# A change to a kernel

A Trainium2 kernel in Tile. Each change is traced through the code before it is run; then its result is given, and at the end why.

## The inputs

From the reference program:

~~~python
D_MODEL = 1024
BATCH = 1
SEQ = 256
DEPTH = 2
GRID_W = 64
CTX_LEN = 256
N_MIXERS = 2
N_LRU_LAYERS = (DEPTH + N_MIXERS - 1) // N_MIXERS
N_ATTN_LAYERS = DEPTH // N_MIXERS
D_RNN = D_MODEL
N_LRU_BLOCKS = 8
LRU_BLOCK = D_RNN // N_LRU_BLOCKS
CONV_W = 4
LRU_C = 8.0
HEAD_DIM = 64
N_HEADS = D_MODEL // HEAD_DIM
N_KV_HEADS = 4
KV_GROUP = N_HEADS // N_KV_HEADS
ROPE_THETA = 10000.0
Q_BLOCK = 128
N_EXPERTS = 16
N_EXPERT_GROUPS = 4
EXPERTS_PER_GROUP = N_EXPERTS // N_EXPERT_GROUPS
TOP_K = 2
EXPERT_FF = 512
N_MOD = 6
EPS = 1e-6
kernel_name = "hybrid_rglru_gqa_grouped_moe_dit"
~~~

The reference program's inputs, by name, type and shape:

~~~text
x: float32 [1, 256, 1024]
c: float32 [1, 1024]
ctx: float32 [1, 256, 1024]
c_ctx: float32 [1024]
ada_w: float32 [2, 1024, 6144]
ada_b: float32 [2, 6144]
norm_mix_w: float32 [2, 1024]
norm_ffn_w: float32 [2, 1024]
lru_in_w: float32 [1, 1024, 2048]
lru_conv_w: float32 [1, 4, 1024]
lru_conv_b: float32 [1, 1024]
lru_gate_a_w: float32 [1, 2, 8, 128, 128]
lru_gate_a_b: float32 [1, 2, 1024]
lru_gate_x_w: float32 [1, 2, 8, 128, 128]
lru_gate_x_b: float32 [1, 2, 1024]
lru_lambda: float32 [1, 2, 1024]
lru_out_w: float32 [1, 1024, 1024]
attn_qkv_w: float32 [1, 1024, 1536]
attn_q_norm_w: float32 [1, 64]
attn_k_norm_w: float32 [1, 64]
attn_o_w: float32 [1, 1024, 1024]
router_w: float32 [1024, 16]
router_b: float32 [16]
moe_w1: float32 [2, 16, 1024, 512]
moe_w3: float32 [2, 16, 1024, 512]
moe_w2: float32 [2, 16, 512, 1024]
~~~

## The kernel

This version passes the check below. Parts that the changes do not touch are left out, as marked.

~~~python
import itertools
from contextlib import ExitStack
import concourse.bass as bass
import concourse.tile as tile
from concourse import mybir
from concourse._compat import with_exitstack
F32 = mybir.dt.float32
F32R = mybir.dt.float32r
BF16 = mybir.dt.bfloat16
I32 = mybir.dt.int32
AF = mybir.ActivationFunctionType
ALU = mybir.AluOpType
AX = mybir.AxisListType
ET = mybir.EngineType
D = 1024
NK = 8
E = 16
FF = 512
EPS = 1e-6
NW = 7
WX = 2
AHEAD = 4
FAR = 8192
LEAD = 4
QT = 8
NV = 5
EARLY = [[(0, 4), (0, 5)], [(0, 6), (0, 7)], [(0, 8), (0, 9)], [(1, 0), (1, 1)], [(1, 2), (1, 3)], [(1, 4), (1, 5)],
         [(0, 10), (0, 11)], []]
LATE = [sum(EARLY[0:3], []), sum(EARLY[3:8], [])]
FILL = [[(1, 6), (1, 7)], [(1, 8), (1, 9)], [(1, 10), (1, 11)]]
FIRST = 4
ORDERS = [[0, 11, 1, 10, 2, 9, 3, 8, 4, 7, 5, 6], [0, 6, 1, 7, 2, 8, 3, 9, 4, 10, 5, 11]]
C_ID, C_LT, C_IO, C_D2 = 0, 128, 256, 512
C_COS, C_SIN = 768, 896
C_LM = 1024
C_P = 1040
C_J = 1041
C_CG = 1044
C_E = 1108
C_KEY = 1124
C_RANK = 1140
C_N = 1172
@with_exitstack
def hybrid_kernel(ctx: ExitStack, tc: tile.TileContext, x, c, ctxt, c_ctx, ada_w, ada_b, norm_mix_w, norm_ffn_w,
# ... lines 45 to 48 left out
    PSUM = bass.MemoryType.PSUM
    cp = ctx.enter_context(tc.tile_pool(reuse_waits="tile", name="const", bufs=1))
    wp = ctx.enter_context(tc.tile_pool(reuse_waits="tile", name="weights", bufs=NW))
    banks = {}
    def open_banks(name):
        banks["ctx"] = ExitStack()
        banks["pool"] = banks["ctx"].enter_context(tc.tile_pool(reuse_waits="tile", name=name, bufs=8, space=PSUM))
    open_banks("psum0")
    dp = ctx.enter_context(tc.tile_pool(reuse_waits="tile", name="dram", bufs=1, space=bass.MemoryType.DRAM))
    def bank(name="bank"):
        return banks["pool"].tile([128, 512], F32, tag="bank", name=name)
    def show(name, ap):
        if dbg is not None and name in dbg:
            nc.gpsimd.dma_start(dbg[name], ap)
    jobs = []
    live = {}
    state = {"sent": 0, "held": 0}
    counts, wanted, issued = {}, {}, []
    def kview(w, n0, n1):
        return w[:, n0:n1].rearrange("(k p) f -> p k f", p=128)
    def add_job(key, parts):
        jobs.append((key, parts))
    def send(pool=wp):
        if state["sent"] >= len(jobs):
            return
        key, parts = jobs[state["sent"]]
        state["sent"] += 1
        t = pool.tile([128, 4096], F32, tag="w", name="w")
        kw = {}
        if key[0] in ("w1", "w2", "w3") and key[2] >= FIRST:
            i, k = key[1:]
            if (i, k) not in wanted:
                cnk, eok = counts[i]
                wanted[i, k] = (nc.values_load(cnk[0:1, k:k + 1], engines=[ET.SP], min_val=0, max_val=512),
                                nc.values_load(eok[0:1, k:k + 1], engines=[ET.SP], min_val=0, max_val=E - 1))
            kw["cond"] = wanted[i, k][0] > 0
            parts = [(0, 4096, parts(wanted[i, k][1]))]
        for lo, hi, src in parts:
            dst = t[:, lo:hi]
            nd = len(src.shape)
            if nd == 3:
                dst = dst.rearrange("p (a b) -> p a b", a=src.shape[1])
            if nd == 3:
                m = src.shape[1] // 2
                pieces = [(dst[:, :m], src[:, :m]), (dst[:, m:], src[:, m:])]
            for d1, s1 in pieces:
                ins = nc.sync.dma_start(d1, s1, **kw)
                if state.get("after") is not None and state["held"] < AHEAD:
                    state["held"] += 1
                    tc.add_manual_dep(ins.ins, state["after"].ins.name, mybir.DependencyInfo(
                        mybir.DependencyClass.Sync, mybir.DependencyReason.DATA), reason="reads before loads")
                if len(issued) >= AHEAD:
                    tc.add_manual_dep(ins.ins, issued[-AHEAD].ins.name, mybir.DependencyInfo(
                        mybir.DependencyClass.Sync, mybir.DependencyReason.DATA), reason="few loads in flight")
                issued.append(ins)
        live[key] = t, pool
    def take(key):
        return live[key][0]
    def done(key, more=True):
        pool = live.pop(key)[1]
        if more:
            send(pool)
    def mm3(pb, wh, wl, xh, xl, start, stop):
        nc.tensor.matmul(pb, wh, xh, start=start, stop=False, skip_group_check=True)
        nc.tensor.matmul(pb, wh, xl, start=False, stop=False, skip_group_check=True)
        nc.tensor.matmul(pb, wl, xh, start=False, stop=stop, skip_group_check=True)
    def ada_job(i, n):
        add_job(("ada", i, n), [(0, 4096, kview(ada_w[i], n * 512, n * 512 + 512))])
# ... lines 117 to 131 left out
    def moe_jobs(i):
        for e in range(E):
            for name, w, d in (("w1", moe_w1, 0), ("w3", moe_w3, 0), ("w2", moe_w2, 1)):
                for k in [e - d] + ([e] if d and e == E - 1 else []):
                    if 0 <= k < FIRST:
                        add_job((name, i, k), [(0, 4096, w[i, k].rearrange("(k p) f -> p k f", p=128))])
                    elif k >= FIRST:
                        add_job((name, i, k), lambda r, w=w: w[i, bass.ds(r, 1)].rearrange("o (k p) f -> p (o k) f", p=128))
    for t in sum(FILL[:2], []):
        ada_job(*t)
    moe_jobs(0)
    for n in (2, 0, 1):
        add_job(("qkv", n), [(0, 4096, kview(attn_qkv_w[0], n * 512, n * 512 + 512))])
    for h in range(2):
        add_job(("o", h), [(0, 4096, kview(attn_o_w[0], h * 512, h * 512 + 512))])
    for t in FILL[2]:
        ada_job(*t)
    moe_jobs(1)
    cst = cp.tile([128, C_N], F32, name="cst")
# ... lines 151 to 153 left out
    ip = init.enter_context(tc.tile_pool(reuse_waits="tile", name="init", bufs=1, side="right"))
    crow = ip.tile([16, 128], F32, name="crow")
    nc.scalar.dma_start(crow[0:8, :], c_ctx.rearrange("(k p) -> k p", p=128))
    nc.scalar.dma_start(crow[8:16, :], c[0].rearrange("(k p) -> k p", p=128))
    xr = cp.tile([128, 4, D], F32, name="xr")
# ... lines 159 to 162 left out
    v1 = ip.tile([128, 128], F32, name="v1")
    v2 = ip.tile([128, 128], F32, name="v2")
    nc.gpsimd.memset(v2, 0.0)
    def rows(t, at, src):
        n = src.shape[0]
        nc.gpsimd.dma_start(t[at:at + n, :], src)
    rows(v1, 0, ada_b.rearrange("i (n p) -> (i n) p", p=128))
    rows(v1, 96, norm_mix_w.rearrange("i (n p) -> (i n) p", p=128))
    rows(v1, 112, norm_ffn_w.rearrange("i (n p) -> (i n) p", p=128))
    rows(v2, 0, lru_conv_w[0].rearrange("i (n p) -> (i n) p", p=128))
    rows(v2, 32, lru_gate_a_b[0].rearrange("i (n p) -> (i n) p", p=128))
    rows(v2, 48, lru_gate_x_b[0].rearrange("i (n p) -> (i n) p", p=128))
    rows(v2, 64, lru_lambda[0].rearrange("i (n p) -> (i n) p", p=128))
    rows(v2, 80, lru_conv_b[0].rearrange("(n p) -> n p", p=128))
    eps = cp.tile([128, 1], F32, name="eps")
    nc.vector.memset(eps, EPS)
    eps64 = cp.tile([128, 1], F32, name="eps64")
# ... lines 180 to 182 left out
    st = cp.tile([128, NK, 32], F32, name="st")
# ... lines 184 to 186 left out
    vt = cp.tile([128, 256], F32, name="vt")
# ... lines 188 to 190 left out
    def vectors():
        pt = bank()
        nc.tensor.transpose(pt[:, 0:128], v1, ident)
        nc.tensor.transpose(pt[:, 128:256], v2, ident)
        nc.vector.tensor_copy(vt, pt[:, 0:256])
        init.close()
    rw = cp.tile([128, NK, E], F32, name="rw")
    rb = cp.tile([128, E], F32, name="rb")
    qkw = cp.tile([128, 2, 64], F32, name="qkw")
    lt_b = cp.tile([128, 128], BF16, name="lt_b")
    io_b = cp.tile([128, 256], BF16, name="io_b")
    dup_b = cp.tile([128, 256], BF16, name="dup_b")
    ones_b = cp.tile([128, 128], BF16, name="ones_b")
    def tables():
        nc.gpsimd.dma_start(cst[:, 128:C_N], cf[:, 128:C_N])
        nc.gpsimd.dma_start(rw, router_w.rearrange("(k p) e -> p k e", p=128))
        nc.gpsimd.dma_start(rb, router_b.unsqueeze(0).to_broadcast([128, E]))
        nc.gpsimd.dma_start(qkw[:, 0, :], attn_q_norm_w.to_broadcast([128, 64]))
        nc.gpsimd.dma_start(qkw[:, 1, :], attn_k_norm_w.to_broadcast([128, 64]))
        nc.vector.tensor_copy(lt_b, cst[:, C_LT:C_LT + 128])
        nc.vector.tensor_copy(io_b, cst[:, C_IO:C_IO + 256])
        nc.vector.tensor_copy(dup_b, cst[:, C_D2:C_D2 + 256])
        nc.vector.memset(ones_b, 1.0)
    adT = [cp.tile([128, 48, 2], F32, name=f"adT{i}") for i in range(2)]
    adx = ctx.enter_context(tc.tile_pool(reuse_waits="tile", name="adx", bufs=2))
    def ada_mm(i, n, more=True):
        w = take(("ada", i, n)).rearrange("p (k f) -> p k f", k=NK)
        pa = bank()
        for r in range(2):
            for g in range(4):
                nc.tensor.matmul(pa[32 * g:32 * g + 32, :], st[:, 4 * r + g, :], w[:, 4 * r + g, :],
                                 start=r == 0, stop=r == 1, skip_group_check=True, tile_position=(0, 32 * g))
        done(("ada", i, n), more)
        ra = adx.tile([128, 512], F32, tag="ra", name="ra")
        nc.scalar.activation(ra, pa, AF.Copy)
        return ra
    def ada_sum(i, n, ra):
        pb = bank()
        for q in range(4):
            nc.tensor.transpose(pb[:, q * 128:(q + 1) * 128], ra[:, q * 128:(q + 1) * 128], ident)
        rs = adx.tile([128, 4, 2], F32, tag="rs", name="rs")
        nc.vector.tensor_reduce(rs, pb.rearrange("p (q g j) -> p q j g", q=4, g=4)[:, :, 0:2, :], AX.X, ALU.add)
        nc.vector.tensor_add(adT[i][:, 4 * n:4 * n + 4, :], rs,
                             adab[:, i * 48 + 4 * n:i * 48 + 4 * n + 4].unsqueeze(2).to_broadcast([128, 4, 2]))
    def adas(*todo):
        ras = [ada_mm(*t) for t in todo]
        for t, ra in zip(todo, ras):
            ada_sum(*t, ra)
    SH_M, SC_M, G_M, SH_F, SC_F, G_F = range(6)
    def vec(i, m):
        return adT[i][:, m * 8:m * 8 + 8, :]
    def scale_vec(i, m, gain0, name):
        t = cp.tile([128, NK, 2], F32, name=name)
        g = vt[:, gain0 + i * 8:gain0 + i * 8 + 8].unsqueeze(2).to_broadcast([128, NK, 2])
        nc.vector.scalar_tensor_tensor(t, vec(i, m), 1.0, g, ALU.add, ALU.mult)
        return t
    def spread(dst, v, j):
        for h in range(2):
            pb = bank()
            for k in range(4):
                nc.tensor.matmul(pb[:, k * 128:(k + 1) * 128], v[:, 4 * h + k, j:j + 1].to_broadcast([128, 128]),
                                 ident, start=True, stop=True)
            nc.scalar.activation(dst[:, h * 512:(h + 1) * 512], pb, AF.Copy)
    def normed(pool, hT, first, second):
        junk = pool.tile([128, D], BF16, tag="junk", name="junk", bufs=1)
        ss = pool.tile([128, 4], F32, name="ss", bufs=1)
        xn = [pool.tile([128, 2, D], F32, tag="xn", name="xn") for _ in range(2)]
# ... lines 258 to 278 left out
    def modulate(pool, xT, hi, lo, between):
        A = scale_vec(0, SC_M, 96, "am0")
        B = vec(0, SH_M)
        for k in range(NK):
            m = pool.tile([128, 512], F32, tag="m", name="m", bufs=3)
# ... lines 284 to 293 left out
    yr0 = dp.tile([512, D], F32, name="yr0")
    rbb = cp.tile([128, 2, E], F32, name="rbb")
    def biases(i, conds):
        B, nj = vec(i, SH_F), len(conds)
        pr = bank()
        for z, j in enumerate(conds):
            for k in range(NK):
                nc.tensor.matmul(pr[:, z * E:(z + 1) * E], B[:, k, j:j + 1].to_broadcast([128, 128]), rw[:, k, :],
                                 start=k == 0, stop=k == NK - 1)
        nc.vector.tensor_add(rbb[:, 0:nj, :], pr[:, 0:nj * E].rearrange("p (j e) -> p j e", j=nj),
                             rb.unsqueeze(1).to_broadcast([128, nj, E]))
    class Router:
        def __init__(self, i, chunks, pool):
            self.i, self.chunks, self.pool = i, chunks, pool
            C = len(chunks)
            self.conds = sorted({a // 2 for a in chunks})
            self.hr = dp.tile([128 * C, D], F32, name=f"hr{i}")
            self.yr = yr0 if i == 0 else out[0]
            self.lg = cp.tile([128, C, E], F32, name=f"lg{i}")
            self.gm, self.ab, self.bb = {}, {}, {}
            self.plain = len(self.conds) == 1
            for j in self.conds:
                self.gm[j] = pool.tile([128, D], F32, name=f"gm{j}", bufs=1)
                if self.plain:
                    continue
                self.ab[j] = pool.tile([128, D], F32, name=f"ab{j}", bufs=1)
                self.bb[j] = pool.tile([128, D], F32, name=f"bb{j}", bufs=1)
        def spreads(self):
            self.A = A = scale_vec(self.i, SC_F, 112, f"af{self.i}")
            self.B = vec(self.i, SH_F)
            self.xT, self.ss = {}, {}
            for j in self.conds:
                spread(self.gm[j], vec(self.i, G_M), j)
                if self.plain:
                    break
                spread(self.ab[j], A, j)
                spread(self.bb[j], vec(self.i, SH_F), j)
                if j == 0:
                    biases(0, self.conds)
            self.rwa = {}
            for j in self.conds:
                self.rwa[j] = t = self.pool.tile([128, NK, E], F32, name=f"rwa{j}", bufs=1)
                nc.vector.tensor_mul(t, rw, A[:, :, j:j + 1].to_broadcast([128, NK, E]))
        def gains(self, pool):
            self.gfv = [pool.tile([128, D >> v], F32, name=f"gf{v}") for v in range(3)]
            gf = self.gfv[0]
            spread(gf, vec(self.i, G_F), 1)
            for v in (1, 2):
                G = 1 << v
                for g in range(G):
                    ps = slice(g * (128 >> v), (g + 1) * (128 >> v))
                    nc.scalar.activation(self.gfv[v][ps, :], gf[ps, g * (D >> v):(g + 1) * (D >> v)], AF.Copy)
        def residual(self, n, half, pb):
            a = self.chunks[n]
            sl = slice(half * 512, half * 512 + 512)
            t = self.pool.tile([128, 512], F32, tag="rt", name="rt")
            nc.vector.tensor_mul(t, pb, self.gm[a // 2][:, sl])
            nc.vector.tensor_add(xr[:, a, sl], xr[:, a, sl], t)
        def norm(self, n):
            q, a = self.pool, self.chunks[n]
            self.ss[n] = ss = q.tile([128, 1], F32, tag="ss", name="ss")
            junk = q.tile([128, D], BF16, tag="junk", name="junk", bufs=1)
# ... lines 356 to 358 left out
            if n == len(self.chunks) - 1:
                nc.scalar.activation(q.tile([128, 1], F32, name="warm", bufs=1), junk[:, 0:1], AF.Exp, scale=0.0)
            h = q.tile([128, D], F32, tag="h", name="h")
# ... lines 362 to 369 left out
        def turn(self, n, s):
            if s == 0:
                self.xT[n] = self.pool.tile([128, D], F32, tag="xT", name="xT", bufs=1)
            pb = bank()
            for k in range(4):
                kk = 4 * s + k
                nc.tensor.transpose(pb[:, k * 128:(k + 1) * 128], xr[:, self.chunks[n], kk * 128:(kk + 1) * 128], ident)
            if s == 0:
                nc.scalar.activation(self.xT[n][:, 0:512], pb, AF.Copy)
            else:
                nc.vector.tensor_copy(self.xT[n][:, 512:1024], pb)
        def scaled(self, dst, pb, s, vector=False):
            j = self.conds[0]
            for k in range(4):
                kk, cs = 4 * s + k, slice(k * 128, k * 128 + 128)
                a, b = self.A[:, kk, j:j + 1], self.B[:, kk, j:j + 1]
                if vector:
                    nc.vector.tensor_scalar(dst[:, cs], pb[:, cs], a, b, ALU.mult, ALU.add)
                else:
                    nc.scalar.activation(dst[:, cs], pb[:, cs], AF.Identity, bias=b, scale=a)
        def logits(self, n):
            pl, j = bank(), self.chunks[n] // 2
            for k in range(NK):
                nc.tensor.matmul(pl[:, 0:E], self.xT[n][:, k * 128:(k + 1) * 128], self.rwa[j][:, k, :], start=k == 0,
                                 stop=k == NK - 1)
            nc.vector.scalar_tensor_tensor(self.lg[:, n, :], pl[:, 0:E], self.ss[n], rbb[:, self.conds.index(j), :], ALU.mult, ALU.add)
    def project_out(R, src, key, fill=()):
        C = len(R.chunks)
        for half in range(2):
            w = take((key, half)).rearrange("p (k f) -> p k f", k=NK)
            for n in range(C):
                pb = bank()
                for k in range(NK):
                    if half == 1 and n > 0 and k == 3:
                        R.turn(n - 1, 1)
                    if half == 1 and n > 0 and k == 6:
                        R.logits(n - 1)
                    if half == 1 and k == 7:
                        R.turn(n, 0)
                    nc.tensor.matmul(pb, src[:, k, n * 128:(n + 1) * 128], w[:, k, :], start=k == 0, stop=k == NK - 1)
                R.residual(n, half, pb)
                if half == 0 and n == 0:
                    adas(*fill)
                if half == 1:
                    R.norm(n)
                    if R.i == 1:
                        nc.scalar.dma_start(R.yr[n * 128:(n + 1) * 128, :], xr[:, R.chunks[n], :])
            done((key, half))
        R.turn(C - 1, 1)
        R.logits(C - 1)
    k8 = cp.tile([128, 16], F32, name="k8")
    k8n = cp.tile([128, 16], F32, name="k8n")
    k4 = cp.tile([128, 16], F32, name="k4")
    sw = cp.tile([128, 4, 16], F32, name="sw")
# ... lines 424 to 442 left out
    with tc.tile_pool(reuse_waits="tile", name="big0", bufs=1) as bp:
        hctx = ExitStack()
        hctx.enter_context(tc.manual_schedule(engines={ET.Pool}))
        hp = hctx.enter_context(tc.tile_pool(reuse_waits="tile", name="h0", bufs=1))
        hlo = hp.tile([128, NK, 512], F32R, name="hlo")
        yT = bp.tile([128, NK, 512], F32, name="yT")
        upad = hp.tile([128, 2, 260], F32, name="upad")
        nc.gpsimd.memset(upad, 0.0)
        whi = {}
        def split(name, b):
            w = take((name, b // 4)).rearrange("p (k f) -> p k f", k=NK)[:, :, (b % 4) * 128:(b % 4) * 128 + 128]
            at = 2048 * (name == "ing")
            h, lo = (parts[:, at + z * 1024:at + (z + 1) * 1024].rearrange("p (k f) -> p k f", k=NK) for z in range(2))
            nc.vector.tensor_copy(h, w)
            nc.gpsimd.tensor_sub(lo, w, h)
            whi[name, b] = h, lo
            if b % 4 == 3:
                done((name, b // 4))
        def split_gates(b):
            g = take("gates").rearrange("p (c n e) -> p c n e", c=4, n=8)[:, :, b, :]
            h, lo = (hp.tile([128, 4, 128], F32R, tag=f"g{z}", name=f"g{z}") for z in range(2))
            nc.vector.tensor_copy(h, g)
            nc.gpsimd.tensor_sub(lo, g, h)
            whi["gates", b] = h, lo
            if b == 7:
                done("gates")
        with tc.tile_pool(reuse_waits="tile", name="n0", bufs=2) as n0, \
# ... lines 470 to 476 left out
            hhi = wp.tile([128, 4096], F32R, tag="w", name="hhi").rearrange("p (k t) -> p k t", k=NK)
            parts = wp.tile([128, 4096], F32R, tag="w", name="parts")
# ... lines 479 to 485 left out
        with tc.tile_pool(reuse_waits="tile", name="m0", bufs=1) as mp:
            def product(name, b):
                h, lo = whi.pop((name, b))
                pb = bank()
                for k in range(NK):
                    mm3(pb, h[:, k, :], lo[:, k, :], hhi[:, k, :], hlo[:, k, :], k == 0, k == NK - 1)
                return pb
            def front(b):
# ... lines 494 to 496 left out
                uc = mp.tile([128, 512], F32, tag="uc", name="uc", bufs=2)
# ... lines 498 to 502 left out
                uh = mp.tile([128, 512], F32R, tag="uh", name="uh")
                ul = mp.tile([128, 512], F32R, tag="ul", name="ul")
# ... lines 505 to 507 left out
            def gate_mm(b, uh, ul):
                gh, gl = whi.pop(("gates", b))
                r = {}
                for m in range(2):
                    for d in range(2):
                        pg = bank()
                        mm3(pg, gh[:, 2 * m + d, :], gl[:, 2 * m + d, :], uh, ul, True, True)
                        t = mp.tile([128, 512], F32, tag=f"g{m}{d}", name=f"g{m}{d}")
                        bias = (gab, gxb)[m][:, d * 8 + b:d * 8 + b + 1]
                        nc.scalar.activation(t, pg, AF.Sigmoid, bias=bias)
                        r[m, d] = t
                return r
            def back(b, uc, r, pg):
                e = {}
                for d in range(2):
                    col = d * 8 + b
                    e[d] = mp.tile([128, 512], F32, tag=f"e{d}", name=f"e{d}")
                    nc.scalar.activation(e[d], r[0, d], AF.Exp, scale=k8n[:, col:col + 1])
                    nc.scalar.activation(r[0, d], r[0, d], AF.Tanh, scale=k4[:, col:col + 1])
                gl = mp.tile([128, 512], F32, tag="gl", name="gl")
# ... lines 528 to 550 left out
            for b in range(8):
# ... lines 552 to 564 left out
                if b == 5:
                    zero = mp.tile([128, 256], F32, name="zero")
# ... lines 567 to 575 left out
        with tc.tile_pool(reuse_waits="tile", name="o0", bufs=2) as op:
# ... lines 577 to 582 left out
    def moe(R, after=None):
        with ExitStack() as ctx2:
            ctx2.enter_context(tc.manual_schedule(engines={ET.PE}))
            moe_(R, ctx2.enter_context(tc.tile_pool(reuse_waits="tile", name=f"route{R.i}", bufs=1, side="right")),
                 after is not None)
        if after is not None:
            for k in (("w1", E - 2), ("w3", E - 2), ("w2", E - 2), ("w1", E - 1)):
                done((k[0], R.i, k[1]), False)
            after(R.yr)
    def moe_(R, rp, early):
        i, chunks, conds, hr, yr, lg = R.i, R.chunks, R.conds, R.hr, R.yr, R.lg
        C = len(chunks)
        T = 128 * C
        NX = 2
        xg = [rp.tile([128, D], F32, name=f"xg{a}") if i == 0 else xr[:, a, :] for a in range(NX)]
        xh = rp.tile([128, D], F32, name="xh")
        sx = [rp.tile([128, FF], F32, name=f"sx{a}") if i == 0 or a > 1 else
              adx.tile([128, FF], F32, tag="ra", name=f"sx{a}") for a in range(4)]
# ... lines 601 to 603 left out
        with tc.tile_pool(reuse_waits="tile", name=f"r{i}", bufs=1) as q:
            V = rp.tile([128, C, E, NV], BF16, name="V")
# ... lines 606 to 608 left out
            def small(shape, name, dt=F32):
                return q.tile(shape, dt, name=name, bufs=1)
# ... lines 611 to 657 left out
            cn = rp.tile([128, E], I32, name="cn")
            nc.vector.tensor_copy(cn, pcn[:, 0:E])
            cnf = rp.tile([128, E], F32, name="cnf")
            nc.vector.tensor_copy(cnf, pcn[:, 0:E])
            show(f"cn{i}", cn)
            ps1 = rp.tile([128, C * E], F32, name="ps1")
# ... lines 664 to 667 left out
            gate = rp.tile([128, C, E], F32, name="gate")
            nc.vector.tensor_mul(gate, pm.rearrange("p (c e) -> p c e", c=C), mx.unsqueeze(2).to_broadcast([128, C, E]))
            def values(lo, hi, gv):
                for s in range(3):
                    nc.vector.tensor_copy(V[:, :, lo:hi, 2 + s], gv[:, :, lo:hi])
                    if s < 2:
                        nc.vector.tensor_sub(gv[:, :, lo:hi], gv[:, :, lo:hi], V[:, :, lo:hi, 2 + s])
# ... lines 675 to 677 left out
        wk = work.enter_context(tc.tile_pool(reuse_waits="tile", name=f"moe{i}", bufs=2))
        banks["ctx"].close()
        mp = work.enter_context(tc.tile_pool(reuse_waits="tile", name=f"psm{i}", bufs=2, space=PSUM))
        def mbank(tag, bufs):
            return mp.tile([128, 512], F32, tag=tag, name=tag, bufs=bufs)
        class Lists:
            def __init__(self, e, b0, nb, pool, tag):
                self.e, self.b0, self.nb, self.pool, self.tag = e, b0, nb, pool, tag
            def match(self):
                self.ohs = []
                w = 128 * self.nb
                for n in range(C):
                    oh = wk.tile([128, w], BF16, tag=f"oh{self.tag}", name="oh", bufs=2 * C if self.tag == "m" else C)
                    at = (ps1v if self.e < FIRST else psp)[:, n, self.e:self.e + 1]
                    if self.b0 == 0:
                        nc.vector.tensor_scalar(oh[:, 0:w], io_b[:, 0:w], at, None, ALU.is_equal)
                    else:
                        nc.vector.tensor_scalar(oh[:, 0:w], io_b[:, 0:w], 128.0 * self.b0, at, ALU.add, ALU.is_equal)
                    self.ohs.append(oh)
            def collect(self):
                self.pr = mbank("ls", 1) if self.tag == "m" else mbank("py", 2)
                w = self.nb * NV
                for b in range(self.nb):
                    for n in range(C):
                        nc.tensor.matmul(self.pr[:, b * NV:b * NV + NV], self.ohs[n][:, b * 128:(b + 1) * 128],
                                         V[:, n, self.e, :], start=n == 0, stop=n == C - 1)
                self.r1 = wk.tile([128, w], BF16, tag=f"r1{self.tag}", name="r1", bufs=2)
                nc.vector.tensor_copy(self.r1, self.pr[:, 0:w])
            def index(self):
# ... lines 707 to 711 left out
                r = wk.tile([128, 3, m, NV], F32, tag=f"r{tag}", name="r", bufs=1)
# ... lines 713 to 715 left out
                yi = self.pool.tile([128, 3, m], I32, tag=f"yi{tag}", name="yi", bufs=bufs)
                f = wk.tile([128, 3, m], F32, tag=f"f{tag}", name="f", bufs=1)
# ... lines 718 to 720 left out
                gt = self.pool.tile([128, 3, m], F32, tag=f"gt{tag}", name="gt", bufs=bufs)
                nc.vector.tensor_add(gt, r[:, :, :, 4], r[:, :, :, 3])
                nc.vector.tensor_add(gt, gt, r[:, :, :, 2])
                self.gi, self.yi, self.gt = yi[:, 0], yi, gt
        def gather(dst, idx, rows=128):
            nc.gpsimd.indirect_dma_start(out=dst[0:rows, :], out_offset=None, in_=hr[:, :],
                                         in_offset=bass.IndirectOffsetOnAxis(ap=idx[0:rows, :], axis=0),
                                         bounds_check=T - 1, oob_is_err=False)
        def turn(src, hT, act=True):
            for s in range(2):
                pb = mbank("tp", 2)
                for k in range(4):
                    kk = 4 * s + k
                    nc.tensor.transpose(pb[:, k * 128:(k + 1) * 128], src[:, kk * 128:(kk + 1) * 128], ident)
                dst = hT[:, 4 * s:4 * s + 4, :].rearrange("p k t -> p (k t)")
                if R.plain:
                    R.scaled(dst, pb, s, s == 1)
                elif act:
                    nc.scalar.activation(dst, pb, AF.Copy)
                else:
                    nc.vector.tensor_copy(dst, pb)
        def up(v, hT, W1, W3, s):
            G = 1 << v
            Tn = 128 // G
            fg = FF // G
            p1, p3 = mbank("up", 2), mbank("up", 2)
            for pw, W in ((p1, W1), (p3, W3)):
                for k in range(NK):
                    for g in range(G):
                        nc.tensor.matmul(pw[g * Tn:(g + 1) * Tn, 0:fg], hT[:, k, 0:Tn], W[:, k, g * fg:(g + 1) * fg],
                                         start=k == 0, stop=k == NK - 1, skip_group_check=True)
            nc.scalar.activation(s[:, 0:fg], p1[:, 0:fg], AF.Silu)
            nc.vector.tensor_mul(s[:, 0:fg], s[:, 0:fg], p3[:, 0:fg])
        def flip(v, s, aT, tag="pa"):
            fg = FF >> v
            pa = mbank(tag, 1 if tag == "pa" else 2)
            for q in range(fg // 128):
                nc.tensor.transpose(pa[:, q * 128:(q + 1) * 128], s[:, q * 128:(q + 1) * 128], ident)
            for lo in range(0, fg, 256):
                nc.vector.tensor_copy(aT[:, lo:min(fg, lo + 256)], pa[:, lo:min(fg, lo + 256)])
        def rows():
            return wk.tile([128, D], F32, tag="y", name="y", bufs=2) if i == 0 else xr[:, 2 + next(turns) % 2, :]
        def down(v, aT, W2, ls, b):
            G = 1 << v
            Tn = 128 // G
            nq = 4 // G
            y = rows()
            dg = D // G
            order = sorted(range(4), key=lambda f: (f % nq, f))
            for h in range(2 if G == 1 else 1):
                py = mbank("py", 2)
                wd = min(dg, 512)
                for z, f in enumerate(order):
                    g, q = divmod(f, nq)
                    for j in range(G):
                        nc.tensor.matmul(py[j * Tn:(j + 1) * Tn, 0:wd], aT[:, q * 128 + g * Tn:q * 128 + (g + 1) * Tn],
                                         W2[:, f, j * dg + h * 512:j * dg + h * 512 + wd],
                                         start=z == 0, stop=z == 3, skip_group_check=True)
                dst = y[:, h * 512:h * 512 + wd]
                if i == 1:
                    nc.vector.scalar_tensor_tensor(dst, py[:, 0:wd], ls.gt[:, v, b:b + 1], R.gfv[v][:, h * 512:h * 512 + wd],
                                                   ALU.mult, ALU.mult)
                elif h == 0:
# ... lines 784 to 790 left out
        def pick(n, base, fn, none=None):
            with tc.If(n > base + 64) as c0:
                fn(0)
            with c0.Else():
                with tc.If(n > base + 32) as c1:
                    fn(1)
                with c1.Else():
                    with tc.If(n > base) as c2:
                        fn(2)
                    if none is not None:
                        with c2.Else():
                            none()
        main = [ET.PE, ET.Activation, ET.DVE, ET.Pool]
        info, npool = {}, {}
        psp = rp.tile([128, C, E], F32, name="psp")
        def fetch(e):
            npool[e] = nc.values_load((cn if e < FIRST else cnk)[0:1, e:e + 1], engines=[ET.Pool], min_val=0, max_val=T)
            pick(npool[e], 0, lambda v: gather(xg[e % NX], info[e].gi[:, 0:1], 128 >> v))
        def fetch_next(e):
            with tc.If(npool[e] > 128):
                gather(xh, info[e].gi[:, 1:2])
        def new_hT():
            return wk.tile([128, NK, 128], F32, tag="hTe", name="hTe")
        def order():
            key = rp.tile([128, E], F32, name="key")
            nc.vector.scalar_tensor_tensor(key, cnf, 16.0, cst[:, C_KEY:C_KEY + E], ALU.mult, ALU.add)
            pk = rows()[:, 0:E * E].rearrange("p (k e) -> p k e", k=E)
            nc.vector.tensor_tensor(pk, key.unsqueeze(1).to_broadcast([128, E, E]),
                                    key.unsqueeze(2).to_broadcast([128, E, E]), ALU.is_gt)
            nc.vector.tensor_reduce(key, pk, AX.X, ALU.add)
            nc.vector.tensor_tensor(pk, key.unsqueeze(1).to_broadcast([128, E, E]),
                                    cst[:, C_RANK + 16 * i:C_RANK + 16 * i + 16].unsqueeze(2).to_broadcast([128, E, E]),
                                    ALU.is_equal)
            t = rows()[:, 0:C * E * E].rearrange("p (c k e) -> p c k e", c=C, k=E)
            def placed(dst, src):
                nn = src.shape[1]
                nc.vector.tensor_mul(t[:, 0:nn], pk.unsqueeze(1).to_broadcast([128, nn, E, E]),
                                     src.unsqueeze(2).to_broadcast([128, nn, E, E]))
                nc.vector.tensor_reduce(dst, t[:, 0:nn], AX.X, ALU.add)
            cnk = rp.tile([128, E], I32, name="cnk")
            eok = rp.tile([128, E], I32, name="eok")
            ck = rp.tile([128, 1, E], F32, name="ck")
# ... lines 833 to 835 left out
            gp = rp.tile([128, C, E], F32, name="gp")
            placed(psp, ps1v)
            placed(gp, gate)
            values(FIRST, E, gp)
            return cnk, eok
        def lists(e):
            info[e] = Lists(e, 0, 2, rp, "m")
            info[e].match()
        def load_n(e):
            return nc.values_load((cn if e < FIRST else cnk)[0:1, e:e + 1], engines=main, min_val=0, max_val=T)
        hT = new_hT()
        for e in range(FIRST):
# ... lines 848 to 853 left out
                fetch(e)
            if e == 0:
                fetch_next(0)
        turn(xg[0], hT)
        fetch(2)
        work.enter_context(tc.manual_schedule(engines=set(main) - {ET.PE}))
        cnk, eok = counts[i] = order()
        lists(4)
        n, nb = load_n(0), None
        aT = wk.tile([128, 512], F32, name="aT", bufs=1)
        aT1 = wk.tile([128, 512], F32, name="aT1", bufs=1)
        def weights(e, *names):
            return [take((w, i, e)).rearrange("p (k f) -> p k f", k=4 if w == "w2" else NK) for w in names]
        def rest(b, e, n, hT, W1, W3):
            with tc.If(n > 128 * b):
# ... lines 869 to 874 left out
                turn(xh, hT)
                up(0, hT, W1, W3, sr)
                aT2 = wk.tile([128, FF], F32, tag="aT2", name="aT2", bufs=1)
                flip(0, sr, aT2, "py")
# ... lines 879 to 881 left out
        sr = wk.tile([128, FF], F32, name="sr", bufs=1) if C > 2 else None
        def ups(e, n, n1, hT, nxt):
            W1, W3 = weights(e, "w1", "w3")
            def ahead():
                if e + 1 < E:
                    turn(xg[(e + 1) % NX], nxt)
            def first(v):
                up(v, hT, W1, W3, sx[e % 2])
                ahead()
                if v == 0:
                    with tc.If(n > 128):
                        turn(xh, hT)
                        pick(n, 128, lambda v1: up(v1, hT, W1, W3, sx[2 + e % 2]))
                        if C > 2:
                            rest(2, e, n, hT, W1, W3)
            def none():
                with tc.If(n1 > 0):
                    ahead()
            pick(n, 0, first, none if n1 is not None else None)
        def downs(e, n):
            W2, = weights(e, "w2")
            def more(v):
                flip(v, sx[2 + e % 2], aT1, "py")
                down(v, aT1, W2, info[e], 1)
            def second(v):
                down(v, aT, W2, info[e], 0)
                if v == 0:
                    with tc.If(n > 128):
                        pick(n, 128, more)
            pick(n, 0, second)
        for e in range(E + 1):
# ... lines 913 to 941 left out
    actx = ExitStack()
    late = {}
    def spare(name, dt=F32R):
        return wp.tile([128, 4096], dt, tag="w", name=name)
    def enter(yr):
        def pool(name, bufs=1):
            return actx.enter_context(tc.tile_pool(reuse_waits="tile", name=name, bufs=bufs))
        hlo = pool("h1").tile([128, NK, 512], F32R, name="hlo1")
        bp = pool("big1")
        kT = bp.tile([128, 4, 512], F32R, name="kT")
        kTl = bp.tile([128, 4, 512], F32R, name="kTl")
        vv = bp.tile([128, 4, 256], F32, name="vv")
        ap = pool("a1")
        def wide(name, dt=F32R):
            return spare(name, dt).rearrange("p (k f) -> p k f", k=NK)
        wkv, wkvl, hhi = wide("wkv"), wide("wkvl"), wide("hhi")
        misc = spare("misc", F32)
        qd = [misc[:, 2048 + 1024 * z:3072 + 1024 * z].rearrange("p (h b f) -> p h b f", h=8, b=2) for z in range(2)]
        gf = [misc[:, 2048 + 1024 * z:3072 + 1024 * z] for z in range(2)]
        n1 = ExitStack()
        yp = n1.enter_context(tc.tile_pool(reuse_waits="tile", name="n1", bufs=1))
        ys = [misc[:, 1024 * z:1024 * z + 1024] for z in range(2)] + [yp.tile([128, D], F32, name=f"y{z}") for z in (2, 3)]
        A, B = scale_vec(1, SC_M, 96, "am1"), vec(1, SH_M)
        def parts(key, hi, lo, k, low):
            w = take(key).rearrange("p (k f) -> p k f", k=NK)[:, k, :]
            nc.scalar.activation(hi[:, k, :], w, AF.Copy)
            low.tensor_sub(lo[:, k, :], w, hi[:, k, :])
# ... lines 969 to 973 left out
        rope = ap.tile([128, 2, 2, 2, 64], F32, name="rope", bufs=1)
# ... lines 975 to 986 left out
        warm = ap.tile([128, 1], F32, name="warm", bufs=1)
# ... lines 988 to 996 left out
        def gain(a):
            (nc.gpsimd, nc.vector)[a // 2].tensor_mul(ys[a], ys[a], gf[a // 2])
        def add(a):
            nc.vector.tensor_add(xr[:, a, :], xr[:, a, :], ys[a])
            junk = ap.tile([128, D], BF16, tag="rtmp", name="junk", bufs=1)
            ss[a] = ap.tile([128, 1], F32, tag="ss", name="ss", bufs=4)
            nc.scalar.activation(junk, xr[:, a, :], AF.Square, accum_out=ss[a])
            nc.scalar.activation(ss[a], ss[a], AF.Sqrt, bias=eps, scale=1.0 / D)
        def modulated(a):
            nc.vector.reciprocal(ss[a], ss[a])
            if a < 2:
                nc.scalar.activation(ys[a], xr[:, a, :], AF.Copy, scale=ss[a])
            else:
                nc.vector.tensor_scalar(ys[a], xr[:, a, :], ss[a], None, ALU.mult)
        def turn(a):
            j, ts = a // 2, slice(a * 128, a * 128 + 128)
            pbs = [bank(), bank()]
            for h in range(2):
                for k in range(4):
                    nc.tensor.transpose(pbs[h][:, k * 128:(k + 1) * 128], ys[a][:, (4 * h + k) * 128:(4 * h + k + 1) * 128],
                                        ident)
            for h in range(2):
                m = yp.tile([128, 4, 128], F32, tag="m", name="m", bufs=2)
                for k in range(4):
                    kk = 4 * h + k
                    src = pbs[h][:, k * 128:(k + 1) * 128]
                    if h:
                        nc.scalar.activation(m[:, k, :], src, AF.Identity, bias=B[:, kk, j:j + 1], scale=A[:, kk, j:j + 1])
                    else:
                        nc.vector.tensor_scalar(m[:, k, :], src, A[:, kk, j:j + 1], B[:, kk, j:j + 1], ALU.mult, ALU.add)
                ks = slice(4 * h, 4 * h + 4)
                nc.vector.tensor_copy(hhi[:, ks, ts], m)
                (nc.vector, nc.gpsimd)[h].tensor_sub(hlo[:, ks, ts], m, hhi[:, ks, ts])
        def project_kv(a, between=None):
            ts = slice(a * 128, a * 128 + 128)
            kvs[a] = pb = bank()
            for k in range(NK):
                if k == 4 and between is not None:
                    between()
                mm3(pb, hhi[:, k, ts], hlo[:, k, ts], wkv[:, k, :], wkvl[:, k, :], k == 0, k == NK - 1)
        def project(n):
            for k in range(NK):
                parts(("qkv", n), wq, wql, k, nc.gpsimd)
            done(("qkv", n))
            qs[n] = [bank(), bank()]
            for k in range(NK):
                for z in range(2):
                    ts = slice(256 + 128 * z, 384 + 128 * z)
                    mm3(qs[n][z], hhi[:, k, ts], hlo[:, k, ts], wq[:, k, :], wql[:, k, :], k == 0, k == NK - 1)
                    if k < NK - 1 or z == 0:
                        yield
        qs = {}
        def head_rstd(pbs, nh, mean=True):
            n = len(pbs)
            ss = ap.tile([128, n, nh], F32, tag=f"hs{nh}", name="hss", bufs=2)
            for a, pb in enumerate(pbs):
                sq = ap.tile([128, 512], F32, tag="sq", name="sq", bufs=1)
# ... lines 1054 to 1061 left out
        def rotate(dst, qn, m, n, nh):
            co = rope[:, m, n, 0, :].unsqueeze(1).to_broadcast([128, nh, 64])
            nc.vector.tensor_mul(dst, qn, co)
            dv = qn.rearrange("p h (a t f) -> p h a t f", a=2, t=2)
            sv = rope[:, m, n, 1, :].rearrange("p (a t f) -> p a t f", a=2, t=2)
            tmp = ap.tile([128, 512], F32, tag="rtmp", name="rtmp", bufs=1)
            tv = tmp[:, 0:nh * 64].rearrange("p (h a t f) -> p h a t f", a=2, t=2, f=16)
            for t in range(2):
                for a2 in range(2):
                    nc.vector.tensor_mul(tv[:, :, a2, t, :], dv[:, :, a2, 1 - t, :],
                                         sv[:, a2, t, :].unsqueeze(1).to_broadcast([128, nh, 16]))
            nc.vector.tensor_add(dst, dst, tmp[:, 0:nh * 64].rearrange("p (h f) -> p h f", f=64))
        kds = {}
        def keys(*todo):
            rs = head_rstd([kvs[a] for a in todo], 4)
            late["rk"] = rs
            for z, a in enumerate(todo):
                nc.scalar.activation(vv[:, a, :], kvs[a][:, 256:512], AF.Copy)
                kn = ap.tile([128, 8, 64], F32, tag="qq", name="kn", bufs=1)[:, 0:4, :]
                nc.vector.tensor_mul(kn, kvs[a][:, 0:256].rearrange("p (h f) -> p h f", f=64),
                                     rs[:, z, :].unsqueeze(2).to_broadcast([128, 4, 64]))
                kd = ap.tile([128, 4, 2, 64], F32, tag="kd", name="kd", bufs=2)
# ... lines 1084 to 1089 left out
        def turn_keys(*todo):
            for a in todo:
                kd = kds[a]
                pb = bank()
                for h in range(4):
                    nc.tensor.transpose(pb[:, h * 128:(h + 1) * 128], kd[:, h, :, :].rearrange("p b f -> p (b f)"), ident)
                pv, ts = pb.rearrange("p (h t) -> p h t", h=4), slice(a * 128, a * 128 + 128)
                nc.scalar.activation(kT[:, :, ts], pv, AF.Copy)
                nc.vector.tensor_sub(kTl[:, :, ts], pv, kT[:, :, ts])
        def queries(half, n):
            qq = ap.tile([128, 8, 64], F32, tag="qq", name="qq", bufs=1)
            rotate(qq, qs[half][n].rearrange("p (h f) -> p h f", f=64), 0, n, 8)
            nc.scalar.activation(qd[n][:, :, 0, :].bitcast(F32R), qq, AF.Copy)
            nc.vector.tensor_sub(qd[n][:, :, 1, :], qq, qd[n][:, :, 0, :])
        def turn_queries(half, n):
            for g in range(2):
                pb = bank()
                for h in range(4):
                    nc.tensor.transpose(pb[:, h * 128:(h + 1) * 128],
                                        qd[n][:, 4 * g + h, :, :].rearrange("p b f -> p (b f)"), ident)
                at = half * 8 + 4 * g
                nc.scalar.activation(qT[:, at:at + 4, n * 128:(n + 1) * 128], pb.rearrange("p (h t) -> p h t", h=4), AF.Copy)
        with tc.manual_schedule(engines={ET.PE, ET.Activation, ET.DVE, ET.Pool}):
# ... lines 1113 to 1120 left out
            modulated(3)
            project_kv(2, lambda: turn(3))
            for a in range(2):
                add(a)
        project_kv(3)
        def norms(half):
            rs = head_rstd(qs[half], 8, False)
            rn = ap.tile([128, 2, 8], F32, name=f"rn{half}", bufs=1)
            nc.vector.tensor_scalar(rn, rs, -1.0, None, ALU.mult)
            late["rs", half] = rs, rn
        def go(steps, n):
            for _ in itertools.islice(steps, n):
                pass
# ... lines 1134 to 1141 left out
        qT = pool("q1").tile([128, 16, 256], F32R, name="qT")
# ... lines 1143 to 1154 left out
        turn_keys(0, 1)
        nc.scalar.activation(warm, late["rk"][:, 0, 0:1], AF.Exp)
        order.__exit__(None, None, None)
        def steps():
# ... lines 1159 to 1172 left out
            send()
        late.update(qT=qT, kT=kT, kTl=kTl, vv=vv, ap=ap, steps=steps())
    oT = xr[:, 0:2, :].rearrange("p a (k t) -> p (a k) t", k=4)
    combos = [(pr, u, n) for pr in range(8) for u in range(2) for n in range(2)]
    class Heads:
        def __init__(self):
            self.qT, self.kT, self.kTl, self.vv, self.ap = (late[s] for s in ("qT", "kT", "kTl", "vv", "ap"))
            self.pT = spare("pT", F32).rearrange("p (z s t) -> p z s t", z=4, s=4)
            self.pe = spare("pe", F32).rearrange("p (z t) -> p z t", z=NK)
            self.pes, self.at = {}, 0
        def score(self, pr, u, n):
            h = 2 * pr + u
            sb = bank()
            q = self.qT[:, h, n * 128:(n + 1) * 128]
            rs, rn = (t[:, n, h % 8:h % 8 + 1] for t in late["rs", h // 8])
            for sl in (slice(256, 512), slice(0, 128), slice(128, 256)) if pr == 0 else (slice(0, 512),):
                nc.tensor.matmul(sb[:, sl], q, self.kT[:, h // 4, sl], start=True, stop=False, skip_group_check=True)
                nc.tensor.matmul(sb[:, sl], q, self.kTl[:, h // 4, sl], start=False, stop=True, skip_group_check=True)
            mx = self.ap.tile([128, 2], F32, tag="mx", name="mx", bufs=4)
            nc.vector.tensor_reduce(mx[:, 0:1], sb, AX.X, ALU.max)
# ... lines 1193 to 1199 left out
        def flip(self, pr, u, n):
            pe = self.pes.pop((pr, u, n))
            tb = bank()
            for s in range(4):
                nc.tensor.transpose(tb[:, s * 128:(s + 1) * 128], pe[:, s * 128:(s + 1) * 128], ident)
            dst = self.pT[:, 2 * (pr % 2) + u, :, n * 128:(n + 1) * 128]
            if n == 0 and (u == 0 or pr > 3):
                nc.vector.tensor_copy(dst, tb.rearrange("p (s t) -> p s t", s=4))
            else:
                nc.scalar.activation(dst, tb.rearrange("p (s t) -> p s t", s=4), AF.Copy)
        def weigh(self, pr):
            kv = pr // 2
            ob = bank()
            for s in range(4):
                for u in range(2):
                    nc.tensor.matmul(ob[64 * u:64 * u + 64, 0:256], self.vv[:, s, kv * 64:kv * 64 + 64],
                                     self.pT[:, 2 * (pr % 2) + u, s, :], start=s == 0, stop=s == 3, skip_group_check=True)
            nc.scalar.activation(oT[:, pr, :], ob[:, 0:256], AF.Copy)
        def step(self, t):
            if t < len(combos):
                self.score(*combos[t])
            if 0 <= t - 4 < len(combos):
                self.flip(*combos[t - 4])
            if t >= 10 and t % 4 == 2:
                self.weigh((t - 10) // 4)
    moe(R0, enter)
    with actx:
        heads = Heads()
        for t in range(len(combos) + 7):
            heads.step(t)
            next(late["steps"], None)
        for _ in range(2):
            send()
    wx = ctx.enter_context(tc.tile_pool(reuse_waits="tile", name="weights1", bufs=WX))
    for _ in range(WX):
        send(wx)
    gp = ctx.enter_context(tc.tile_pool(reuse_waits="tile", name="gains", bufs=1, side="right"))
    with ExitStack() as _:
        with tc.tile_pool(reuse_waits="tile", name="o1", bufs=2) as op:
            R1 = Router(1, [2, 3], op)
            with tc.manual_schedule(engines={ET.PE}):
                R1.spreads()
                project_out(R1, oT, "o")
                adas(*FILL[2])
                R1.gains(gp)
    show("xr2", xr)
    moe(R1)
    banks["ctx"].close()
def _constants():
    import numpy as np
# ... lines 1250 to 1279 left out
    a[:, C_CG:C_CG + 64] = np.repeat(np.arange(4) - FAR // 128, 16)
    return a
_INS = ['x', 'c', 'ctx', 'c_ctx', 'ada_w', 'ada_b', 'norm_mix_w', 'norm_ffn_w', 'lru_in_w', 'lru_conv_w', 'lru_conv_b',
        'lru_gate_a_w', 'lru_gate_a_b', 'lru_gate_x_w', 'lru_gate_x_b', 'lru_lambda', 'lru_out_w', 'attn_qkv_w',
        'attn_q_norm_w', 'attn_k_norm_w', 'attn_o_w', 'router_w', 'router_b', 'moe_w1', 'moe_w3', 'moe_w2']
_OUTS = [((1, 256, 1024), 'float32')]
def kernel(**inputs):
# ... lines 1287 to 1293 left out
    for name in _INS + ['consts']:
        a = _constants() if name == 'consts' else _np.ascontiguousarray(inputs[name])
        arrays[f"in_{name}_dram"] = a
        args.append(nc.dram_tensor(f"in_{name}_dram", a.shape, _mybir.dt.from_np(a.dtype), kind="ExternalInput").ap())
    for i, (shape, dtype) in enumerate(_OUTS):
        dt = _mybir.dt.from_np(_np.dtype(dtype))
        args.append(nc.dram_tensor(f"out_{i}_dram", shape, dt, kind="ExternalOutput").ap())
# ... lines 1301 to 1303 left out
    got = tuple(r.results[0][f"out_{i}_dram"] for i in range(len(_OUTS)))
    return got[0]
~~~

## The check

Each version is built for the chip and then run in the instruction-level simulator with its race detector on. The run must end, and the outputs must be finite and agree with the reference within bounds. A version can fail by a data race, a semaphore race, a deadlock, NaN or inf, wrong values, a read of memory that it has not written, or a refusal by the build. The simulator fills memory that was never written with NaN and refuses most reads of bytes that still belong to an earlier tile. Tile gives a tile its slot at its first write; tiles of one tag take their slots in the order in which the code first writes them, while other ready work may be reordered; a deadlock over slots is found when the kernel is built. The race detector takes semaphore waits and drains, with what follows from them, as order. Queue order serves between TensorE's matmuls and transposes, except in the row-tile case below; on another engine it does not order a compute instruction's write after an earlier compute instruction's read, whatever the distance. It also counts as data races, when nothing orders them, two engines on one PSUM bank and 32-partition quadrant, reads included; two matmuls from different row tiles of one tiling mode into one bank and quadrant; and two Pool instructions in which different Q7 cores both read or both write the same 16 partitions, the cores being counted from each operand's start partition. A wait on an engine's compute instruction covers its earlier compute instructions. Most reads of SBUF or PSUM bytes last written under another tensor's name are refused, padding included.

## Change 1, to the kernel above

~~~diff
--- before.py
+++ after.py
@@ -56,6 +56,8 @@
     open_banks("psum0")
     dp = ctx.enter_context(tc.tile_pool(reuse_waits="tile", name="dram", bufs=1, space=bass.MemoryType.DRAM))
     def bank(name="bank"):
+        if "spare" in banks:
+            return banks["spare"]()
         return banks["pool"].tile([128, 512], F32, tag="bank", name=name)
     def show(name, ap):
         if dbg is not None and name in dbg:
@@ -213,7 +215,7 @@
         nc.vector.memset(ones_b, 1.0)
     adT = [cp.tile([128, 48, 2], F32, name=f"adT{i}") for i in range(2)]
     adx = ctx.enter_context(tc.tile_pool(reuse_waits="tile", name="adx", bufs=2))
-    def ada_mm(i, n, more=True):
+    def ada_mm(i, n, more=True, ra=None):
         w = take(("ada", i, n)).rearrange("p (k f) -> p k f", k=NK)
         pa = bank()
         for r in range(2):
@@ -221,7 +223,8 @@
                 nc.tensor.matmul(pa[32 * g:32 * g + 32, :], st[:, 4 * r + g, :], w[:, 4 * r + g, :],
                                  start=r == 0, stop=r == 1, skip_group_check=True, tile_position=(0, 32 * g))
         done(("ada", i, n), more)
-        ra = adx.tile([128, 512], F32, tag="ra", name="ra")
+        if ra is None:
+            ra = adx.tile([128, 512], F32, tag="ra", name="ra")
         nc.scalar.activation(ra, pa, AF.Copy)
         return ra
     def ada_sum(i, n, ra):
@@ -334,8 +337,8 @@
             for j in self.conds:
                 self.rwa[j] = t = self.pool.tile([128, NK, E], F32, name=f"rwa{j}", bufs=1)
                 nc.vector.tensor_mul(t, rw, A[:, :, j:j + 1].to_broadcast([128, NK, E]))
-        def gains(self, pool):
-            self.gfv = [pool.tile([128, D >> v], F32, name=f"gf{v}") for v in range(3)]
+        def gains(self):
+            self.gfv = [late["gp"].tile([128, D >> v], F32, name=f"gf{v}") for v in range(3)]
             gf = self.gfv[0]
             spread(gf, vec(self.i, G_F), 1)
             for v in (1, 2):
@@ -854,6 +857,13 @@
                 fetch(e)
             if e == 0:
                 fetch_next(0)
+        banks["spare"] = lambda: mbank("up", 2)
+        if i == 1:
+            ras = [ada_mm(*t, ra=rows()[:, 0:512]) for t in FILL[2]]
+            for t, ra in zip(FILL[2], ras):
+                ada_sum(*t, ra)
+            R.gains()
+        del banks["spare"]
         turn(xg[0], hT)
         fetch(2)
         work.enter_context(tc.manual_schedule(engines=set(main) - {ET.PE}))
@@ -1233,15 +1243,13 @@
     wx = ctx.enter_context(tc.tile_pool(reuse_waits="tile", name="weights1", bufs=WX))
     for _ in range(WX):
         send(wx)
-    gp = ctx.enter_context(tc.tile_pool(reuse_waits="tile", name="gains", bufs=1, side="right"))
+    late["gp"] = ctx.enter_context(tc.tile_pool(reuse_waits="tile", name="gains", bufs=1, side="right"))
     with ExitStack() as _:
         with tc.tile_pool(reuse_waits="tile", name="o1", bufs=2) as op:
             R1 = Router(1, [2, 3], op)
             with tc.manual_schedule(engines={ET.PE}):
                 R1.spreads()
                 project_out(R1, oT, "o")
-                adas(*FILL[2])
-                R1.gains(gp)
     show("xr2", xr)
     moe(R1)
     banks["ctx"].close()
~~~

### Trace

1. The hunks, in order.
   - `bank()` returns `banks["spare"]()` whenever that key is set.
   - `ada_mm` takes an optional `ra`, which replaces its own `adx` tile of tag `ra`.
   - `gains` drops its pool argument and uses `late["gp"]` for the three `gf` tiles.
   - `moe_` sets `spare` to `mbank("up", 2)` after the `FIRST` loop. For `i == 1` it then runs both `FILL[2]` items, with `ra=rows()[:, 0:512]`, and `R.gains()`. Afterwards it deletes the key.
   - The tail stores the `gains` pool in `late["gp"]` and loses `adas(*FILL[2])` and `R1.gains(gp)`.

2. Names. `late` is assigned at the outer level before `enter` and filled with `late["gp"]` before `moe(R1)`. `gains` runs only for `i == 1`, so the closure finds both. `rows`, `mbank` and `ada_mm` are defined above the new block. `turns` is defined in a line left out. `order()` calls `rows()` a few printed lines below the insertion, and between the two stand only `turn`, `fetch(2)` and a context entry, none of which defines it. The name therefore exists by then.

3. Is the PSUM pool behind `bank` still open there? `banks["ctx"].close()` ran earlier in `moe_`, so the old pool would be gone. The new branch covers each `bank()` call in the block: one per `ada_mm`, one per `ada_sum`, two in `spread`. For `i == 0` the key is set and deleted with no call between. The printed tags sum to `ls` 1 + `py` 2 + `tp` 2 + `up` 2 + `pa` 1 = 8 banks, and no tag is added.

4. Do two `up` slots suffice, with PE in code order under `manual_schedule(engines={ET.PE})`?
   - `ada_mm(1,10)` takes slot 0 and `ada_mm(1,11)` slot 1.
   - `ada_sum` for 10 needs a slot. It comes free when `nc.scalar.activation(ra, pa, AF.Copy)` has read the first `pa`, and that waits only for the first eight matmuls.
   - `ada_sum` for 11 takes the slot freed by the second copy.
   - The two `spread` banks follow the two `tensor_reduce` reads.
   - The first `up(...)` follows the two `spread` copies.
   Every release depends on earlier PE work only, so no cycle over slots forms.

5. Bank conflicts. In `ada_mm` four column tiles write partitions 32g to 32g+31 of one bank. They are column tiles with a full 128-row contraction, in different quadrants, so each `start=r == 0` clears only its own quadrant. The PSUM page of the Trainium skill puts the zero region at bank times written quadrants, so the groups keep their sums. The copies by ScalarE and the reduces by VectorE read those same tiles, and Tile orders them by tile dependencies. The operands are SBUF to PE, and PSUM to ACT or DVE, all fp32: legal.

6. Where does `ra` live? In the second MoE pass `sx[0]` and `sx[1]` are `adx` tiles of tag `ra`, bufs 2. Two more `ra` tiles requested after them would meet the slot order. The new argument avoids that: the first `rows()` gives `xr[:, 2, :]` and the next `xr[:, 3, :]`, or the reverse by parity. Either way the two differ, so the second `ada_mm` does not overwrite the first `ra` before its transposes.

7. Is anything in `xr` chunks 2 and 3 still wanted? `R1.chunks` is [2, 3].
   - Their readers in `R1` are `R.residual`, the `R.turn` transposes, `norm`, and `nc.scalar.dma_start(R.yr[...], xr[:, R.chunks[n], :])`, all traced in `project_out`, before `moe(R1)`.
   - The new ScalarE writes come later in trace order on the same tile, so Tile makes them wait for the transposes and the store DMA.
   - The experts gather from `hr`, and `xg` is `xr[:, 0:2]`.
   - After the block, `order()` takes `rows()` for `pk` and `t` and writes before reading. Two extra `turns` leave the parity unchanged.
   The bytes stay under the name `xr`, and the transposes read exactly columns 0:512, which the activation has just written.

8. Weights. Are the jobs still taken and refilled in order?
   - After the two `o` jobs come (1,10), (1,11), then `w1 0, w3 0, w1 1, w3 1, w2 0, w1 2, w3 2, w2 1, w1 3` and so on.
   - With 7 + 2 slots, once both `o` tiles are done nine jobs are live: the two ada jobs and seven MoE jobs up to `w3 2`.
   - The two `done` calls now happen inside `moe_` and send `w2 1` and `w1 3`.
   - Could those need `counts[1]`, which is set only by `order()` below? The test is `key[2] >= FIRST` with FIRST = 4. The keys are 1 and 3, so both take the plain branch.
   - The sequence of `done` calls remains o, o, ada, ada, then experts, because the expert loop `for e in range(E + 1)` lies below.
   Each send goes into the pool whose tile was just released, in the same order as before, so tag `w` sees no new order. The `issued[-AHEAD]` chain holds the same loads in the same order.

9. Values. n = 10 and 11 write `adT[1]` columns 40 to 47. That is exactly `vec(1, G_F)`, m = 5, columns 40:48. `R1.spreads()` uses G_M (16:24), SC_F (32:40) and SH_F (24:32), and `R.scaled` uses the last two. None reads 40:48 early. Nothing in the printed `project_out` uses `gfv`.

10. Does `gains` still precede its reader? `gfv` is read only in `down`, under `if i == 1`, within the expert loop. `spread(gf, ...)` and the copies for v = 1, 2 are traced before it. For v = 2 the slices cover four groups of 32 partitions by 256 columns, and for v = 1 two groups of 64 by 512, so every byte of each tile is written.

11. Space and pool nesting. The `gains` pool opens on the right before `route1`, but its tiles are now requested after `route1` opens above it. Can a lower pool take tiles late? `cp` receives `lg1` and `af1` while later pools are open, so pool sizes follow tiles requested after later opens. The pool lives in `ctx` either way and holds the same 4 + 2 + 1 KiB per partition. `ra` now adds nothing, so SBUF does not grow.

12. ACT and DVE are not yet under manual order at the block; `manual_schedule(engines=set(main) - {ET.PE})` is entered two lines later. Could a later ACT instruction block the `gf` copies? The later ACT users need `up` or `tp` banks written by PE, which keeps code order, and a new `up` tile cannot be placed before the copy that releases its slot. The `turn(xg[0], hT)` after the block uses `tp`, which the block does not touch. `fetch(2)` writes `xr[:, 0]`, disjoint from chunks 2 and 3, and follows the transposes of expert 0.

13. Weighing. The riskiest new access is the ScalarE write of `ra` over residual chunks 2 and 3. It is closed by the store `nc.scalar.dma_start(R.yr[...], xr[...])` and the transposes traced earlier on the same tile, which Tile orders. Next come the two recycled `up` banks, closed by the PE order in step 4. The remaining doubt lies in the partly unseen loop at `for e in range(FIRST)` and the unseen expert loop. No printed line leads to a fault, so the forecast is a pass.

Verdict before the run: it passes the check (chance of passing: 83 in 100).

### Result

The version passed the check.

## Why change 1 passed

A near version deadlocked:

~~~text
DeadlockException: Deadlock detected!
Tile ra_15443 (needed by I-15444, InstActivation from kernel.py::227) is waiting for a slot of tag 'ra' (without tag= or offset=, a tile's tag is its name) of pool 'adx' (bufs=2); all of that tag's slots are held by sx0_15214, sx1_15215.
Tile w_15941 (needed by I-15942, InstDMACopy from kernel.py::97) is waiting for a slot of tag 'w' (without tag= or offset=, a tile's tag is its name) of pool 'weights' (bufs=7); all of that tag's slots are held by w_14711, w_15038, w_15041, w_15108, w_15187, w_15440, w_15454.
If the tiles on a line above must be live at the same time, raise bufs= for their tag or give some of them another tag.
[cut]
~~~

From that version to this one:

~~~diff
--- before.py
+++ after.py
@@ -216,5 +216,5 @@
     adT = [cp.tile([128, 48, 2], F32, name=f"adT{i}") for i in range(2)]
     adx = ctx.enter_context(tc.tile_pool(reuse_waits="tile", name="adx", bufs=2))
-    def ada_mm(i, n, more=True):
+    def ada_mm(i, n, more=True, ra=None):
         w = take(("ada", i, n)).rearrange("p (k f) -> p k f", k=NK)
         pa = bank()
@@ -224,5 +224,6 @@
                                  start=r == 0, stop=r == 1, skip_group_check=True, tile_position=(0, 32 * g))
         done(("ada", i, n), more)
-        ra = adx.tile([128, 512], F32, tag="ra", name="ra")
+        if ra is None:
+            ra = adx.tile([128, 512], F32, tag="ra", name="ra")
         nc.scalar.activation(ra, pa, AF.Copy)
         return ra
@@ -859,5 +860,7 @@
         banks["spare"] = lambda: mbank("up", 2)
         if i == 1:
-            adas(*FILL[2])
+            ras = [ada_mm(*t, ra=rows()[:, 0:512]) for t in FILL[2]]
+            for t, ra in zip(FILL[2], ras):
+                ada_sum(*t, ra)
             R.gains()
         del banks["spare"]
~~~

The place where this could most easily have broken is the staging tile `ra`. In the second MoE pass `sx[0]` and `sx[1]` are `adx` tiles of tag `ra`, and that pool has `bufs=2`. The near version called `adas(*FILL[2])` at this point, so `ada_mm` asked for a third `ra` tile. The message says `ra_15443`, needed by the activation I-15444, waits while both slots are held by `sx0_15214` and `sx1_15215`. The expert loop that uses those tiles comes later in PE's fixed order, after the `ada_sum` transposes that need `ra`, so the wait closes a cycle. The second message line, `w_15941` behind seven held `weights` slots, is likely a consequence.

The passing version gives `ada_mm` the argument `ra=rows()[:, 0:512]`. For `i == 1`, `rows()` returns `xr[:, 2 + next(turns) % 2, :]`, so two successive calls give chunks 2 and 3 in some order and no slot is requested. Those chunks are free by then: the transposes and `nc.scalar.dma_start(R.yr[...], xr[...])` were traced earlier, and Tile orders the new writes after them.

The deciding rule, that a tile waits until a slot of its tag is free, comes from the message; the check's account of Tile adds that a tile takes its slot at its first write.

On a chip. No chip run of this version is shown, and a pass in the simulator leaves that open.

The trace in hindsight. The forecast was right, for the real cause. Step 6 decided it, with step 7 clearing the borrowed bytes.

Step 4: that the copy "waits only for the first eight matmuls", and that every release "depends on earlier PE work only", is false; the copy writes `ra` over an `xr` chunk, so it also waits for that chunk's earlier readers, the store DMA among them, as step 7 says. Those readers do not depend on the new block, so no cycle follows.

Step 5: the reduces "read those same tiles" is false; `tensor_reduce` reads `pb`, the tile written by `ada_sum`'s transposes, and only the ScalarE copy reads `pa`.

Step 10: "`gfv` is read only in `down`" is false; `gains` itself reads `gfv[0]`, as `gf`, to fill the v = 1 and v = 2 tiles.

Step 2 inferred `turns` from an unseen line. Step 8's nine live jobs and step 12's ACT order rest partly on left-out lines. The pass settles that the name exists and that this build finds no slot cycle.

To carry over. When work that requests a pooled tile is moved to a later point, list which tiles of that tag are still live there and whether their release lies behind the moved work in a fixed engine order. If a live buffer is borrowed instead, check that its last readers are traced before the new write.
